# A change to a kernel

A Trainium2 kernel in Tile. Each change is traced through the code before it is run; then its result is given, and at the end why.

## The inputs

From the reference program:

~~~python
D_MODEL = 1024
BATCH = 1
SEQ = 256
DEPTH = 2
MEM_LEN = 256
DA_HEADS = 8
DA_HEAD_DIM = 64
DA_V_DIM = 2 * DA_HEAD_DIM
DA_WIDTH = DA_HEADS * DA_V_DIM
QK_WIDTH = DA_HEADS * 2 * DA_HEAD_DIM
LAMBDA_INIT_SCALE = 0.1
CONV_WIDTH = 512
CONV_K = 3
MEM_HEADS = 4
MEM_HEAD_DIM = 128
MEM_WIDTH = MEM_HEADS * MEM_HEAD_DIM
N_BRANCH = 3
ROPE_THETA = 10000.0
Q_BLOCK = 128
N_EXPERTS = 16
N_GROUPS = 4
EXPERTS_PER_GROUP = N_EXPERTS // N_GROUPS
TOP_K = 2
D_FF_EXPERT = 512
EXPERT_BLOCK = 128
LN_EPS = 1e-5
RMS_EPS = 1e-5
DEEPNORM_ALPHA = (2 * DEPTH) ** 0.25
DEEPNORM_BETA = (8 * DEPTH) ** -0.25
IN_SIZES = (QK_WIDTH, QK_WIDTH, DA_WIDTH, CONV_WIDTH, CONV_WIDTH, CONV_WIDTH, MEM_WIDTH, N_BRANCH * D_MODEL)
IN_COLS = sum(IN_SIZES)
IN_SPLITS = tuple(sum(IN_SIZES[:i + 1]) for i in range(len(IN_SIZES) - 1))
kernel_name = 'hybrid_diffattn_shortconv_memxattn_grouped_moe'
~~~

The reference program's inputs, by name, type and shape:

~~~text
x: float32 [1, 256, 1024]
mem: float32 [1, 256, 1024]
positions: int32 [1, 256]
w_in: float32 [2, 1024, 8192]
lambda_q1: float32 [2, 64]
lambda_k1: float32 [2, 64]
lambda_q2: float32 [2, 64]
lambda_k2: float32 [2, 64]
diff_subln_g: float32 [2, 128]
conv_w: float32 [2, 3, 512]
w_mem_kv: float32 [2, 1024, 1024]
w_br_attn: float32 [2, 1024, 1024]
w_br_conv: float32 [2, 512, 1024]
w_br_mem: float32 [2, 512, 1024]
w_out: float32 [2, 1024, 1024]
ln1_g: float32 [2, 1024]
ln1_b: float32 [2, 1024]
ln2_g: float32 [2, 1024]
ln2_b: float32 [2, 1024]
w_router: float32 [1024, 16]
router_bias: float32 [16]
w_exp_gate: float32 [2, 16, 1024, 512]
w_exp_up: float32 [2, 16, 1024, 512]
w_exp_down: float32 [2, 16, 512, 1024]
~~~

## The kernel

This version passes the check below.

~~~python
import math
from contextlib import ExitStack, nullcontext
import numpy as np
import concourse.bass as bass
import concourse.tile as tile
from concourse import mybir
from concourse.bass import ds
from concourse._compat import with_exitstack
F32 = mybir.dt.float32
F32R = mybir.dt.float32r
BF = mybir.dt.bfloat16
I32 = mybir.dt.int32
AF = mybir.ActivationFunctionType
OP = mybir.AluOpType
AX = mybir.AxisListType
PE = mybir.EngineType.PE
D = 1024
S = 256
DEPTH = 2
H = 8
KD = D // 128
E = 16
EG = 4
CAP = 64
FF = 512
ALPHA = (2 * DEPTH) ** 0.25
EPS = 1e-5
NEG = -1.0e30
LAM = [0.8 - 0.6 * math.exp(-0.3 * l) for l in range(DEPTH)]
TWO_PI = 2.0 * math.pi
C1 = 6.28125
C2 = float(np.float32(math.floor((TWO_PI - C1) * 2 ** 20) / 2 ** 20))
C3 = float(np.float32(TWO_PI - C1 - C2))
MAGIC = 12582912.0
REV = (0, 0, 0, 1)
WARM = 20
WARM2 = 0
FILL = 20700
NU = 5
BETWEEN = 3
AHEAD = 8
MORE = 3
STEADY = 9
HL_BUFS = 6
S_BUFS = 12
X_BUFS = 3
L_BUFS = 15
@with_exitstack
def trunk(ctx: ExitStack, tc: tile.TileContext, x, mem, positions, w_in, lq1, lk1, lq2, lk2, subln, conv_w,
          w_kv, w_ba, w_bc, w_bm, w_out, ln1_g, ln1_b, ln2_g, ln2_b, w_router, r_bias, w_eg, w_eu, w_ed,
          cst, out):
    nc = tc.nc
    const = ctx.enter_context(tc.tile_pool(name="const", bufs=1))
    sb = ctx.enter_context(tc.tile_pool(name="sb", bufs=1))
    ps = ctx.enter_context(tc.tile_pool(name="ps", bufs=1, space=bass.MemoryType.PSUM))
    ctx.enter_context(tc.manual_schedule(engines={PE}))
    def bank(shape, tag="g", dtype=F32):
        return ps.tile(shape, dtype, name="ps_" + tag, tag=tag, bufs=4)
    def big(shape, dtype, name):
        return sb.tile(shape, dtype, name=name, tag="L", bufs=L_BUFS)
    def small(shape, dtype, name):
        return sb.tile(shape, dtype, name=name, tag="S", bufs=S_BUFS)
    def other(shape, dtype, name):
        return sb.tile(shape, dtype, name=name, tag="X", bufs=X_BUFS)
    def row_bcast(src, n):
        return bass.AP(tensor=src.tensor, offset=src.offset, ap=[[0, 128], [1, n]])
    def ws(w, c0):
        return [((slice(0, 8),), w[:, c0:c0 + 256].rearrange("(k p) n -> p k n", p=128))], (8, 256)
    def mv(w, r0, c0):
        return [((slice(0, 4),), w[r0:r0 + 512, c0:c0 + 512].rearrange("(k p) n -> p k n", p=128))], (4, 512)
    def proj_tiles(w, p):
        return [([((slice(0, 4),), w[2 * p + i].rearrange("(p k) n -> p k n", p=128)[:, h * 4:h * 4 + 4, :])], (4, 512))
                for h in range(2) for i in range(2)]
    def down_tiles(w, p):
        return [([((slice(0, 2),), w[2 * p + i].rearrange("(p k) n -> p k n", p=128)[:, h * 2:h * 2 + 2, :])], (2, 1024))
                for h in range(2) for i in range(2)]
    def rows(w, r0):
        return [((slice(0, 2),), w[r0:r0 + 256, :].rearrange("(k p) n -> p k n", p=128))], (2, 1024)
    plan = []
    def plan_mem(l):
        plan.extend([ws(w_kv[l], 0), ws(w_kv[l], 256), mv(w_kv[l], 0, 512), mv(w_kv[l], 512, 512)])
    for l in range(DEPTH):
        wi = w_in[l]
        plan_mem(l)
        for p in range(4):
            plan += [ws(wi, p * 256), ws(wi, 1024 + p * 256)]
            if p % 2 == 0:
                c = 2048 + (p // 2) * 512
                plan += [mv(wi, 0, c), mv(wi, 512, c)]
        plan += [ws(wi, 4608), ws(wi, 4864)]
        for j in range(2):
            plan += [ws(wi, 4096 + j * 256), ws(wi, 3584 + j * 256), ws(wi, 3072 + j * 256)]
        for j in range(4):
            c = j * 256
            plan += [ws(wi, 5120 + i * 1024 + c) for i in range(3)]
            if 0 < j < 3:
                plan.append(rows(w_out[l], c - 256))
            plan.append(ws(w_ba[l], c))
            plan.append(([((slice(0, 4),), w_bc[l][:, c:c + 256].rearrange("(k p) n -> p k n", p=128)),
                          ((slice(4, 8),), w_bm[l][:, c:c + 256].rearrange("(k p) n -> p k n", p=128))],
                         (8, 256)))
        plan += [rows(w_out[l], 512), rows(w_out[l], 768)]
        plan += proj_tiles(w_eg[l], 0) + proj_tiles(w_eu[l], 0)
        for p in range(E // 2):
            if p + 1 < E // 2:
                plan += proj_tiles(w_eg[l], p + 1)
            plan += down_tiles(w_ed[l], p)
            if p + 1 < E // 2:
                plan += proj_tiles(w_eu[l], p + 1)
    raws = {}
    state = {"fetched": 0, "taken": 0, "ahead": AHEAD}
    def fetch():
        i = state["fetched"]
        if i >= len(plan):
            return
        state["fetched"] = i + 1
        parts, (a, b) = plan[i][:2]
        t = sb.tile([128, a, b], F32, name="raw", tag="L", bufs=L_BUFS)
        for (sl,), src in parts:
            nc.sync.dma_start(t[:, sl, :], src)
        raws[i] = t
    def ahead(n=None):
        if n is not None:
            state["ahead"] = n
        while state["fetched"] < min(len(plan), state["taken"] + state["ahead"]):
            fetch()
    def after(ins):
        return tc.issue_after(ins.ins) if ins is not None else nullcontext()
    halves, ready = [], []
    def pump(n=1):
        while n > 0:
            if not halves:
                i = state["taken"]
                if i == len(plan):
                    return
                state["taken"] = i + 1
                raw = raws.pop(i)
                a, b = plan[i][1]
                for h in range(2):
                    if (a, b) == (8, 256):
                        halves.append((raw[:, :, h * 128:(h + 1) * 128], [128, 8, 128]))
                    else:
                        halves.append((raw[:, h * (a // 2):(h + 1) * (a // 2), :], [128, a // 2, b]))
            src, shape = halves.pop(0)
            hi = sb.tile(shape, F32R, name="hi", tag="hi", bufs=HL_BUFS)
            lo = sb.tile(shape, F32R, name="lo", tag="lo", bufs=HL_BUFS)
            with after(state.get("act")):
                nc.scalar.activation(hi, src, AF.Copy)
            with after(state.get("dve")):
                nc.vector.tensor_tensor(lo, src, hi.bitcast(F32), op=OP.subtract)
            ready.append((hi, lo))
            n -= 1
            if not halves:
                ahead()
    def whole():
        assert not halves and not ready
        i = state["taken"]
        state["taken"] = i + 1
        ahead()
        return raws.pop(i)
    def use():
        if not ready:
            pump()
        return ready.pop(0)
    def take():
        return use(), use()
    def split(hi, lo, src, scale=None):
        if scale is None:
            return (nc.scalar.activation(hi, src, AF.Copy),
                    nc.vector.tensor_tensor(lo, src, hi.bitcast(F32), op=OP.subtract))
        nc.scalar.activation(hi, src, AF.Copy, scale=scale)
        nc.vector.scalar_tensor_tensor(lo, src, scale, hi.bitcast(F32), op0=OP.mult, op1=OP.subtract)
    mm = nc.tensor.matmul
    def ws_block(dst, w, act, k0=0, n=8):
        (wh, wl), (ah, al) = w, act
        for k in range(n):
            mm(dst, wh[:, k0 + k, :], ah[:, k, :], start=(k == 0), stop=False)
            mm(dst, wh[:, k0 + k, :], al[:, k, :], start=False, stop=False)
        for k in range(n):
            mm(dst, wl[:, k0 + k, :], ah[:, k, :], start=False, stop=(k == n - 1))
    ones = const.tile([128, 128], F32, name="ones")
    jp = const.tile([128, 128], I32, name="jp")
    nc.gpsimd.iota(jp, pattern=[[1, 128]], base=0, channel_multiplier=-1)
    mts = {}
    def load_mem(l, eng):
        mt = big([128, 2, D], F32, "mt")
        for t in range(2):
            eng.dma_start(mt[:, t, :], mem[0, t * 128:(t + 1) * 128, :])
        mts[l] = mt
    load_mem(0, nc.sync)
    fetch()
    fetch()
    xt = big([128, 2, D], F32, "xt")
    for t in range(2):
        nc.sync.dma_start(xt[:, t, :], x[0, t * 128:(t + 1) * 128, :])
    ahead()
    posi = small([128, S], I32, "posi")
    nc.scalar.dma_start(posi, row_bcast(positions[0], S))
    cc = const.tile([128, 2], F32, name="cc")
    nc.scalar.dma_start(cc, cst)
    prow = small([62, 128], F32, "prow")
    r0 = 0
    for a, n in ((subln, DEPTH), (conv_w.rearrange("l i (b p) -> (l i b) p", p=128), 12 * DEPTH),
                 (ln1_g.rearrange("l (k p) -> (l k) p", p=128), KD * DEPTH),
                 (ln1_b.rearrange("l (k p) -> (l k) p", p=128), KD * DEPTH),
                 (lq1, 1), (lk1, 1), (lq2, 1), (lk2, 1)):
        src = a if n > 1 else bass.AP(tensor=a.tensor, offset=a.offset, ap=[[128, 1], [1, 128]])
        nc.gpsimd.dma_start(prow[r0:r0 + n, :], src)
        r0 += n
    wr_raw = small([128, KD, E], F32, "wr_raw")
    nc.gpsimd.dma_start(wr_raw, w_router.rearrange("(k p) e -> p k e", p=128))
    rb = const.tile([128, E], F32, name="rb")
    nc.gpsimd.dma_start(rb, row_bcast(r_bias, E))
    i64 = const.tile([128, CAP], F32, name="i64")
    nc.gpsimd.iota(i64, pattern=[[1, CAP]], base=1, channel_multiplier=0, allow_small_or_imprecise_dtypes=True)
    dec16 = const.tile([128, E], F32, name="dec16")
    nc.gpsimd.iota(dec16, pattern=[[-1, E]], base=E, channel_multiplier=0, allow_small_or_imprecise_dtypes=True)
    ident = const.tile([128, 128], F32, name="ident")
    nc.vector.tensor_scalar(ident, jp, 0.0, None, op0=OP.is_equal)
    identb = const.tile([128, 128], BF, name="identb")
    nc.vector.tensor_copy(identb, ident)
    before = const.tile([128, 128], BF, name="before")
    nc.vector.tensor_scalar(before, jp, 0.0, None, op0=OP.is_gt)
    cmask = const.tile([128, 128], F32, name="cmask")
    nc.vector.tensor_scalar(cmask, jp, 0.0, NEG, op0=OP.is_gt, op1=OP.mult)
    onesb = const.tile([128, 128], BF, name="onesb")
    nc.vector.memset(onesb, 1.0)
    nc.gpsimd.memset(ones, 1.0)
    mhalf = const.tile([128, 4], F32, name="mhalf")
    nc.gpsimd.memset(mhalf, -0.5)
    cmask2 = cmask[:, None, :].to_broadcast([128, 2, 128])
    def transposed(src):
        th, tl = big([128, KD, S], F32R, "th"), big([128, KD, S], F32R, "tl")
        for k in range(0, KD, 2):
            b = bank([128, 2, S])
            for a in range(2):
                for t in range(2):
                    nc.tensor.transpose(b[:, a, t * 128:(t + 1) * 128],
                                        src[:, t, (k + a) * 128:(k + a + 1) * 128], ident)
            state["last"] = split(th[:, k:k + 2, :], tl[:, k:k + 2, :], b)
        return th, tl
    def gain_shift(g, b):
        gb = big([128, 2, D], F32, "gb")
        nc.gpsimd.dma_start(gb[:, 0, :], row_bcast(g, D))
        nc.gpsimd.dma_start(gb[:, 1, :], row_bcast(b, D))
        return gb
    def rsqrt(v):
        nc.gpsimd.tensor_scalar(v, v, EPS, None, op0=OP.add)
        nc.gpsimd.tensor_tensor(v, v, mhalf[:, 0:1], op=OP.pow)
    def residual(xt, acc, st, t):
        sm = sb.tile([128, 2], F32, name="rsum", bufs=2)
        nm, rstd = st[:, 0, t:t + 1], st[:, 1, t:t + 1]
        for c in range(2):
            v = xt[:, t, c * 512:(c + 1) * 512]
            nc.vector.scalar_tensor_tensor(v, v, ALPHA, acc[c], op0=OP.mult, op1=OP.add, accum_out=sm[:, c:c + 1])
        nc.vector.tensor_scalar(nm, sm[:, 0:1], sm[:, 1:2], -1.0 / D, op0=OP.add, op1=OP.mult)
        sq = small([128, D], BF, "sqx")
        nc.scalar.activation(sq, xt[:, t, :], AF.Square, bias=nm, accum_out=rstd)
        nc.gpsimd.tensor_scalar(rstd, rstd, 1.0 / D, EPS, op0=OP.mult, op1=OP.add)
        nc.gpsimd.tensor_tensor(rstd, rstd, mhalf[:, 0:1], op=OP.pow)
    def normalise(dst, src, st, gb, t, step=D):
        nc.vector.scalar_tensor_tensor(dst[:, t, :], src[:, t, :], st[:, 0, t:t + 1], gb[:, 0, :],
                                       op0=OP.add, op1=OP.mult)
        for c in range(0, D, step):
            v, b = dst[:, t, c:c + step], gb[:, 1, c:c + step]
            nc.vector.scalar_tensor_tensor(v, v, st[:, 1, t:t + 1], b, op0=OP.mult, op1=OP.add)
    kv = {}
    def mem_units(l):
        act = mT.pop(l)
        km = [small([128, 2, S], F32, "km") for _ in range(2)]
        vm = [small([128, 512], F32, "vm") for _ in range(2)]
        kv[l] = km, vm
        for j in range(2):
            b = bank([128, 2, S])
            w = take()
            for i in range(2):
                ws_block(b[:, i, :], w[i], act)
                yield 2600
            nc.scalar.activation(km[j], b, AF.Copy)
        yield from mv_units(act, vm)
    def mv_units(act, dsts):
        ah, al = act
        b = [bank([128, 512]) for _ in range(2)]
        for i in range(2):
            w = take()
            for h in range(2):
                wh, wl = w[h]
                for a, ww in ((ah, wh), (al, wh), (ah, wl)):
                    for kk in range(2):
                        k = 4 * i + 2 * h + kk
                        for t in range(2):
                            mm(b[t], a[:, k, t * 128:(t + 1) * 128], ww[:, kk, :],
                               start=(k == 0 and a is ah and ww is wh),
                               stop=(k == KD - 1 and ww is wl))
                yield 2600
        for t in range(2):
            nc.scalar.activation(dsts[t], b[t], AF.Copy)
    mT = {0: transposed(mts.pop(0))}
    state["act"], state["dve"] = state["last"]
    units = mem_units(0)
    for _ in range(NU):
        next(units)
    state["act"] = state["dve"] = None
    xT = transposed(xt)
    for _ in units:
        pass
    posf = small([128, S], F32, "posf")
    nc.vector.tensor_copy(posf, posi)
    ang = small([128, S], F32, "ang")
    nc.vector.tensor_scalar(ang, posf, cc[:, 0:1], None, op0=OP.mult)
    rope = {}
    for name, quarter in (("sin", 0.0), ("cos", 0.25)):
        n = small([128, S], F32, "n")
        nc.vector.tensor_scalar(n, ang, 1.0 / TWO_PI, quarter, op0=OP.mult, op1=OP.add)
        nc.vector.tensor_scalar(n, n, MAGIC, None, op0=OP.add)
        nc.vector.tensor_scalar(n, n, MAGIC, None, op0=OP.subtract)
        r = small([128, S], F32, "r")
        nc.vector.scalar_tensor_tensor(r, n, -C1, ang, op0=OP.mult, op1=OP.add)
        nc.vector.scalar_tensor_tensor(r, n, -C2, r, op0=OP.mult, op1=OP.add)
        nc.vector.scalar_tensor_tensor(r, n, -C3, r, op0=OP.mult, op1=OP.add)
        if quarter:
            nc.vector.tensor_scalar(r, r, math.pi / 2, None, op0=OP.add)
        nc.vector.tensor_scalar(n, r, math.pi, -TWO_PI, op0=OP.is_gt, op1=OP.mult)
        nc.vector.tensor_add(r, r, n)
        nc.vector.tensor_scalar(n, r, -math.pi, TWO_PI, op0=OP.is_lt, op1=OP.mult)
        nc.vector.tensor_add(r, r, n)
        nc.vector.tensor_scalar(r, r, 3.1415925, -3.1415925, op0=OP.min, op1=OP.max)
        tab = const.tile([128, S], F32, name=name)
        if quarter:
            nc.scalar.activation(tab, r, AF.Sin)
        else:
            nc.scalar.activation(tab, r, AF.Sin, scale=cc[:, 1:2])
        rope[name] = tab
    cosb = rope["cos"][:, None, :].to_broadcast([128, 2, S])
    sinb = rope["sin"][:, None, :].to_broadcast([128, 2, S])
    par, wr = {}, []
    def columns():
        b = bank([128, 62])
        nc.tensor.transpose(b, prow, ident[0:62, 0:62])
        pcol = const.tile([128, 62], F32, name="pcol")
        nc.vector.tensor_copy(pcol, b)
        lpr = const.tile([128, 2], F32, name="lpr")
        nc.vector.tensor_mul(lpr, pcol[:, 58:62:2], pcol[:, 59:62:2])
        par["cw"] = pcol[:, 2:26].rearrange("p (l i b) -> p l i b", l=DEPTH, i=3)
        gcol = pcol[:, 26:58].rearrange("p (a l k) -> p a l k", a=2, l=DEPTH)
        wbs = small([128, 2, DEPTH, E], F32, "wbs")
        for l in range(DEPTH):
            wg, wb = const.tile([128, KD, E], F32, name=f"wr{l}"), small([128, KD, E], F32, "wb")
            nc.vector.tensor_mul(wg, wr_raw, gcol[:, 0, l, :, None].to_broadcast([128, KD, E]))
            nc.vector.tensor_mul(wb, wr_raw, gcol[:, 1, l, :, None].to_broadcast([128, KD, E]))
            for i, w in enumerate((wg, wb)):
                nc.vector.tensor_reduce(wbs[:, i, l, :], w.rearrange("p k e -> p e k"), axis=AX.X, op=OP.add)
            wr.append(wg)
        par["subs"] = const.tile([128, DEPTH], F32, name="subs")
        for l in range(DEPTH):
            nc.vector.tensor_scalar(par["subs"][:, l:l + 1], pcol[:, l:l + 1], 1.0 - LAM[l], None, op0=OP.mult)
        return lpr, wbs
    def sums(lpr, wbs):
        lexp = const.tile([128, 2, DEPTH], F32, name="lexp")
        for l in range(DEPTH):
            b = bank([128, 2])
            mm(b, ones[64 * l:64 * l + 64, :], lpr[64 * l:64 * l + 64, :], start=True, stop=True)
            nc.scalar.activation(lexp[:, :, l], b, AF.Exp)
        nlam = par["nlam"] = const.tile([128, DEPTH], F32, name="nlam")
        nc.vector.tensor_sub(nlam, lexp[:, 1, :], lexp[:, 0, :])
        for l in range(DEPTH):
            nc.vector.tensor_scalar(nlam[:, l:l + 1], nlam[:, l:l + 1], -LAM[l], None, op0=OP.add)
        b = bank([128, 2, DEPTH, E])
        mm(b, ones, wbs, start=True, stop=True)
        wsum = par["wsum"] = const.tile([128, DEPTH, E], F32, name="wsum")
        nc.scalar.activation(wsum, b[:, 0], AF.Copy)
        bw = par["bw"] = const.tile([128, DEPTH, E], F32, name="bw")
        nc.vector.tensor_tensor(bw, b[:, 1], rb[:, None, :].to_broadcast([128, DEPTH, E]), op=OP.add)
    def proj(l, xT, qk, vt, br, late2):
        def one():
            b = bank([128, 2, S])
            w = take()
            for i in range(2):
                ws_block(b[:, i, :], w[i], xT)
                yield 2600
            return b
        for p in range(4):
            for nm in ("q", "k"):
                b = yield from one()
                sw = other([128, 2, S], F32, "sw")
                for o in (0, 64):
                    nc.scalar.activation(sw[o:o + 32], b[o + 32:o + 64], AF.Copy)
                    nc.scalar.activation(sw[o + 32:o + 64], b[o:o + 32], AF.Copy)
                r = small([128, 2, S], F32, nm)
                nc.vector.tensor_mul(r, b, cosb)
                nc.vector.tensor_mul(sw, sw, sinb)
                nc.vector.tensor_add(r, r, sw)
                qk[p, nm] = r
            if p % 2 == 0:
                c = (p // 2) * 512
                yield from mv_units(xT, [vt[:, t, c:c + 512] for t in range(2)])
                qk[p // 2, "v"] = True
        qm = [small([128, 2, S], F32, "qm") for _ in range(2)]
        for j in range(2):
            b = yield from one()
            nc.scalar.activation(qm[j], b, AF.Copy)
        br["qm"] = qm
        for j in range(2):
            b = yield from one()
            cu = small([128, 2, S], F32, "cu")
            nc.scalar.activation(cu, b, AF.Copy)
            b = yield from one()
            z = small([128, 2, S], F32, "z")
            nc.vector.tensor_mul(z, b, cu)
            y = small([128, 2, S], F32, "y")
            for i in range(2):
                c = [par["cw"][:, l, tap, 2 * j + i:2 * j + i + 1] for tap in range(3)]
                nc.vector.tensor_scalar(y[:, i, :], z[:, i, :], c[2], None, op0=OP.mult)
                for sh, w in ((1, c[1]), (2, c[0])):
                    nc.vector.scalar_tensor_tensor(y[:, i, sh:], z[:, i, :S - sh], w, y[:, i, sh:],
                                                   op0=OP.mult, op1=OP.add)
            b = yield from one()
            nc.vector.tensor_mul(y, b, y)
            late2()
            ych, ycl = br["c"]
            split(ych[:, 2 * j:2 * j + 2, :], ycl[:, 2 * j:2 * j + 2, :], y)
    def softmax_parts(b, width, scale, n=2):
        st = sb.tile([128, 3, 2], F32, name="smm", bufs=4)
        nc.vector.tensor_reduce(st[:, 0, :n], b, axis=AX.X, op=OP.max)
        nc.vector.tensor_scalar(st[:, 0, :n], st[:, 0, :n], -scale, None, op0=OP.mult)
        p = small([128, n, width], F32, "p")
        for c in range(n):
            nc.scalar.activation(p[:, c, :], b[:, c, :], AF.Exp, scale=scale, bias=st[:, 0, c:c + 1],
                                 accum_out=st[:, 1, c:c + 1])
        nc.vector.reciprocal(st[:, 2, :n], st[:, 1, :n])
        return p, st[:, 2, :]
    def attention(l, p, qk, vt, yT, fill, values):
        q, k = qk.pop((p, "q")), qk.pop((p, "k"))
        probs = {}
        segs = ((0, 128), (128, 384))
        for h in range(2):
            st = sb.tile([128, 3, 2, 2], F32, name="sm", bufs=4)
            bs = [bank([128, 384], "acc") for _ in range(2)]
            for qb in range(2):
                for c in range(2):
                    r = slice(64 * c, 64 * c + 64)
                    mm(bs[c][:, segs[qb][0]:segs[qb][1]], q[r, h, qb * 128:(qb + 1) * 128],
                       k[r, h, 0:128 * (qb + 1)], start=True, stop=True)
            pr = []
            for c in range(2):
                d = bs[c].rearrange("p (a b) -> p a b", b=128)[:, 0:3:2, :]
                nc.vector.tensor_add(d, d, cmask2)
                for qb in range(2):
                    nc.vector.tensor_reduce(st[:, 0, c, qb:qb + 1], bs[c][:, segs[qb][0]:segs[qb][1]],
                                            axis=AX.X, op=OP.max)
            nc.vector.tensor_scalar(st[:, 0], st[:, 0], -0.125, None, op0=OP.mult)
            for c in range(2):
                e = small([128, 384], F32, "p")
                for qb in range(2):
                    sl = slice(*segs[qb])
                    nc.scalar.activation(e[:, sl], bs[c][:, sl], AF.Exp, scale=0.125,
                                         bias=st[:, 0, c, qb:qb + 1], accum_out=st[:, 1, c, qb:qb + 1])
                pr.append(e)
            nc.vector.reciprocal(st[:, 2], st[:, 1])
            nc.vector.tensor_scalar(st[:, 2, 1], st[:, 2, 1], par["nlam"][:, l:l + 1], None, op0=OP.mult)
            for qb in range(2):
                sl = slice(*segs[qb])
                nc.vector.tensor_scalar(pr[1][:, sl], pr[1][:, sl], st[:, 2, 1, qb:qb + 1], None, op0=OP.mult)
                nc.vector.scalar_tensor_tensor(pr[0][:, sl], pr[0][:, sl], st[:, 2, 0, qb:qb + 1], pr[1][:, sl],
                                               op0=OP.mult, op1=OP.add)
            probs[h] = pr[0]
        fill(6000)
        aT = []
        for h in range(2):
            b = bank([128, 3, 128], "acc")
            for i in range(3):
                nc.tensor.transpose(b[:, i, :], probs[h][:, i * 128:(i + 1) * 128], ident)
            a = small([128, 3, 128], F32, "aT")
            nc.scalar.activation(a, b, AF.Copy)
            aT.append(a)
        fill(2600)
        values(p // 2)
        o = bank([128, 2, 2, 128], "acc")
        for h in range(2):
            c = (2 * p + h) * 128
            a = aT[h]
            mm(o[:, h, 0, :], a[:, 0, :], vt[:, 0, c:c + 128], start=True, stop=True)
            mm(o[:, h, 1, :], a[:, 1, :], vt[:, 0, c:c + 128], start=True, stop=False)
            mm(o[:, h, 1, :], a[:, 2, :], vt[:, 1, c:c + 128], start=False, stop=True)
        sq = small([128, 128], F32, "sq")
        ss = sb.tile([128, 2, 2], F32, name="ss", bufs=2)
        for h in range(2):
            for qb in range(2):
                nc.scalar.activation(sq, o[:, h, qb, :], AF.Square, scale=128.0 ** -0.5,
                                     accum_out=ss[:, h, qb:qb + 1])
        ss4 = ss.rearrange("p a b -> p (a b)")
        nc.gpsimd.tensor_scalar(ss4, ss4, EPS, None, op0=OP.add)
        nc.gpsimd.tensor_tensor(ss4, ss4, mhalf, op=OP.pow)
        on = small([128, 2, 2, 128], F32, "on")
        nc.vector.tensor_mul(on, o, ss[:, :, :, None].to_broadcast([128, 2, 2, 128]))
        fill(2600)
        b = bank([128, 2, S], "acc")
        for h in range(2):
            for qb in range(2):
                nc.tensor.transpose(b[:, h, qb * 128:(qb + 1) * 128], on[:, h, qb, :], ident)
        split(yT[0][:, 2 * p:2 * p + 2, :], yT[1][:, 2 * p:2 * p + 2, :], b, par["subs"][:, l:l + 1])
    def mem_attention(l, br, fill, late2):
        km, vm = kv.pop(l)
        qm = br["qm"]
        for h0 in (0, 2):
            probs = []
            for h in (h0, h0 + 1):
                b = bank([128, 2, S], "acc")
                for qb in range(2):
                    mm(b[:, qb, :], qm[h // 2][:, h % 2, qb * 128:(qb + 1) * 128], km[h // 2][:, h % 2, :], start=True, stop=True)
                pr, rc = softmax_parts(b, S, 128.0 ** -0.5)
                for qb in range(2):
                    nc.vector.tensor_scalar(pr[:, qb, :], pr[:, qb, :], rc[:, qb:qb + 1], None, op0=OP.mult)
                probs.append(pr)
            fill(5200)
            pT = []
            for i in range(2):
                b = bank([128, 2, S], "acc")
                for qb in range(2):
                    for m in range(2):
                        nc.tensor.transpose(b[:, m, qb * 128:(qb + 1) * 128],
                                            probs[i][:, qb, m * 128:(m + 1) * 128], ident)
                a = small([128, 2, S], F32, "pT")
                nc.scalar.activation(a, b, AF.Copy)
                pT.append(a)
            fill(2600)
            b = bank([128, 2, S], "acc")
            for i in range(2):
                h = h0 + i
                for m in range(2):
                    mm(b[:, i, :], vm[m][:, h * 128:(h + 1) * 128], pT[i][:, m, :], start=(m == 0), stop=(m == 1))
            late2()
            ymh, yml = br["m"]
            split(ymh[:, h0:h0 + 2, :], yml[:, h0:h0 + 2, :], b)
    def mixers(l, xT, done):
        qk, br = {}, {}
        vt = big([128, 2, D], F32, "vt")
        yT = []
        def late():
            yT.extend([big([128, KD, S], F32R, "yh"), big([128, KD, S], F32R, "yl")])
        def late2():
            if "c" in br:
                return
            ch, cl = big([128, KD, S], F32R, "ch"), big([128, KD, S], F32R, "cl")
            br["c"] = ch[:, 0:4, :], cl[:, 0:4, :]
            br["m"] = ch[:, 4:8, :], cl[:, 4:8, :]
        gen = proj(l, xT, qk, vt, br, late2)
        def fill(ns):
            while ns > 0:
                try:
                    ns -= next(gen)
                except StopIteration:
                    return
        def values(i):
            while (i, "v") not in qk:
                next(gen)
        for p in range(4):
            if not par:
                fill(5000)
                args = columns()
                fill(5000)
                sums(*args)
            while (p, "k") not in qk:
                next(gen)
            fill(2600)
            if p == 0:
                late()
            attention(l, p, qk, vt, yT, fill, values)
        while "qm" not in br:
            next(gen)
        mem_attention(l, br, fill, late2)
        for _ in gen:
            pass
        acc = None
        def out_proj(j):
            nonlocal acc
            if acc is None:
                acc = [[bank([128, 512], "acc") for _ in range(2)] for _ in range(2)]
            js = j if isinstance(j, tuple) else (j,)
            steps = []
            for j in js:
                w = take()
                m = ms[j]
                steps += [(j, i, a, ww) for i in range(2)
                          for a, ww in ((m[0], w[i][0]), (m[1], w[i][0]), (m[0], w[i][1]))]
            n = len(steps)
            for g in (range(2),) if len(js) == 1 else ((0,), (1,)):
                for s, (j, i, a, ww) in enumerate(steps):
                    for t in g:
                        for c in range(2):
                            mm(acc[t][c], a[:, i, t * 128:(t + 1) * 128], ww[:, 0, c * 512:(c + 1) * 512],
                               start=(j == 0 and s == 0), stop=(j == 3 and s == n - 1))
                    if len(js) > 1 and s == (n - 1, BETWEEN)[g[0]]:
                        done(g[0] and 2, acc)
                if len(js) > 1 and g[0]:
                    done(1, acc)
        ms = []
        for j in range(4):
            tg = []
            for i in range(3):
                b = bank([128, 2, S])
                w = take()
                for h in range(2):
                    ws_block(b[:, h, :], w[h], xT)
                t = small([128, 2, S], F32, "tg")
                nc.scalar.activation(t, b, AF.Tanh, scale=0.5)
                tg.append(t)
            if 0 < j < 3:
                out_proj(j - 1)
            prods = [bank([128, 2, S])]
            w = take()
            for h in range(2):
                ws_block(prods[0][:, h, :], w[h], yT)
            w = take()
            for i, k0 in ((0, 0), (1, 4)):
                b = bank([128, 2, S])
                for h in range(2):
                    ws_block(b[:, h, :], w[h], br["c" if i == 0 else "m"], k0, 4)
                prods.append(b)
            for i in range(3):
                nc.vector.scalar_tensor_tensor(tg[i], tg[i], 1.0, prods[i], op0=OP.add, op1=OP.mult)
                if i:
                    nc.vector.tensor_add(tg[0], tg[0], tg[i])
            mh = small([128, 2, S], F32R, "mh")
            ml = small([128, 2, S], F32R, "ml")
            split(mh, ml, tg[0], 0.5)
            ms.append((mh, ml))
        ahead(AHEAD + MORE)
        out_proj((2, 3))
        return acc
    def turn(xt, t, copies):
        rT = []
        for k in range(0, KD, 4):
            b = bank([128, 4, 128])
            for i in range(4):
                nc.tensor.transpose(b[:, i, :], xt[:, t, (k + i) * 128:(k + i + 1) * 128], ident)
            r = other([128, 4, 128], F32, "rT")
            if copies[k // 4]:
                nc.vector.tensor_copy(r, b)
            else:
                nc.scalar.activation(r, b, AF.Copy)
            rT.append(r)
        return rT
    def scores(l, rT, lt, t):
        b = bank([E, 128])
        for k in range(KD):
            mm(b, wr[l][:, k, :], rT[k // 4][:, k % 4, :], start=(k == 0), stop=(k == KD - 1))
        return nc.scalar.activation(lt[:, t * 128:(t + 1) * 128], b, AF.Copy)
    def route(l, lt, st):
        def rt(shape, name, dtype=F32):
            return sb.tile(shape, dtype, name=name)
        nm, rstd = st[:, 0, :], st[:, 1, :]
        b2 = bank([128, 2, E])
        for t in range(2):
            nc.tensor.transpose(b2[:, t, :], lt[:, t * 128:(t + 1) * 128], ident[0:E, 0:E])
        warm(WARM)
        sh = [128, 2, E]
        v = nc.vector
        lg, l2, key, asb, gw = rt(sh, "lg"), rt(sh, "l2"), rt(sh, "key"), rt(sh, "asb", BF), rt(sh, "gw")
        og = rt([128, 2, 4], "og")
        mx = rt([128, 6, 2], "mx")
        col = lambda i, t: mx[:, i, t:t + 1]
        T = range(2)
        for t in T:
            v.scalar_tensor_tensor(lg[:, t], par["wsum"][:, l, :], nm[:, t:t + 1], b2[:, t, :], op0=OP.mult, op1=OP.add)
        for t in T:
            v.scalar_tensor_tensor(lg[:, t], lg[:, t], rstd[:, t:t + 1], par["bw"][:, l, :], op0=OP.mult, op1=OP.add)
        oh = [rt(sh, f"oh{i}") for i in range(2)]
        def first_of_max(src, i, dst):
            v.tensor_reduce(mx[:, i, :], src, axis=AX.X, op=OP.max)
            for t in T:
                v.scalar_tensor_tensor(key[:, t], src[:, t], col(i, t), dec16, op0=OP.is_equal, op1=OP.mult)
            v.tensor_reduce(mx[:, 2 + i, :], key, axis=AX.X, op=OP.max)
            for t in T:
                v.tensor_scalar(dst[:, t], key[:, t], col(2 + i, t), None, op0=OP.is_equal)
        first_of_max(lg, 0, oh[0])
        v.tensor_reduce(og.rearrange("p t g -> p (t g)"), oh[0].rearrange("p t (g e) -> p (t g) e", g=4),
                        axis=AX.X, op=OP.max)
        v.scalar_tensor_tensor(l2, oh[0], NEG, lg, op0=OP.mult, op1=OP.add)
        v.tensor_scalar(og, og, 1.0, -NEG, op0=OP.subtract, op1=OP.mult)
        v.tensor_tensor(l2.rearrange("p t (g e) -> p (t g) e", g=4), l2.rearrange("p t (g e) -> p (t g) e", g=4),
                        og.rearrange("p t g -> p (t g)")[:, :, None].to_broadcast([128, 8, 4]), op=OP.add)
        first_of_max(l2, 1, oh[1])
        v.tensor_add(asb, oh[0], oh[1])
        b = bank([128, 3, E])
        mm(b[:, 0, :], before, asb[:, 0, :], start=True, stop=True)
        mm(b[:, 1, :], onesb, asb[:, 0, :], start=True, stop=False)
        mm(b[:, 1, :], before, asb[:, 1, :], start=False, stop=True)
        mm(b[:, 2, :], onesb, asb[:, 0, :], start=True, stop=False)
        mm(b[:, 2, :], onesb, asb[:, 1, :], start=False, stop=True)
        slot = rt(sh, "slot")
        v.scalar_tensor_tensor(slot, b[:, 0:2, :], 1.0, asb, op0=OP.add, op1=OP.mult)
        warm(WARM2)
        yield slot
        cnti = rt([128, 1], "cnti", I32)
        v.tensor_reduce(cnti, b[:, 2, :], axis=AX.X, op=OP.max)
        g = nc.gpsimd
        w2, w1 = mx[:, 4, :], mx[:, 5, :]
        g.tensor_tensor(w2, mx[:, 1, :], mx[:, 0, :], op=OP.subtract)
        nc.scalar.activation(w2, w2, AF.Exp)
        g.tensor_scalar(w1, w2, 1.0, None, op0=OP.add)
        v.reciprocal(w1, w1)
        g.tensor_tensor(w2, w2, w1, op=OP.mult)
        gx, rem = rt(sh, "gx"), rt(sh, "rem")
        g.tensor_tensor(gw, oh[0], w1[:, :, None].to_broadcast(sh), op=OP.mult)
        g.tensor_tensor(rem, oh[1], w2[:, :, None].to_broadcast(sh), op=OP.mult)
        g.tensor_tensor(gw, gw, rem, op=OP.add)
        gp = rt([128, 2, E, 3], "gp", BF)
        g.tensor_copy(gp[:, :, :, 0], gw)
        g.tensor_tensor(rem, gw, gp[:, :, :, 0], op=OP.subtract)
        g.tensor_copy(gp[:, :, :, 1], rem)
        g.tensor_tensor(rem, rem, gp[:, :, :, 1], op=OP.subtract)
        g.tensor_copy(gp[:, :, :, 2], rem)
        g.tensor_scalar(gx, slot, CAP + 0.5, 1.0 / ALPHA, op0=OP.is_ge, op1=OP.mult)
        g.tensor_tensor(gx, gx, gw, op=OP.mult)
        yield gx, gp, cnti
    def overflow(l, xt, gx):
        xf = big([128, KD, S], F32, "xf")
        for k in range(0, KD, 2):
            b = bank([128, 2, S])
            for a in range(2):
                for t in range(2):
                    nc.tensor.transpose(b[:, a, t * 128:(t + 1) * 128],
                                        xt[:, t, (k + a) * 128:(k + a + 1) * 128], ident)
            nc.vector.tensor_copy(xf[:, k:k + 2, :], b)
        with tc.For_i(0, E, 1) as e:
            pr = []
            for w in (w_eg[l], w_eu[l]):
                b = [bank([128, FF]) for _ in range(2)]
                for k in range(KD):
                    wt = other([128, FF], F32, "wt")
                    nc.sync.dma_start(wt, w[ds(e, 1), k * 128:(k + 1) * 128, :].rearrange("o p n -> p (o n)"))
                    for t in range(2):
                        mm(b[t], xf[:, k, t * 128:(t + 1) * 128], wt, start=(k == 0), stop=(k == KD - 1))
                pr.append(b)
            hs = []
            for t in range(2):
                hx = other([128, FF], F32, "hx")
                nc.scalar.activation(hx, pr[0][t], AF.Silu)
                nc.vector.tensor_mul(hx, pr[1][t], hx)
                hs.append(hx)
            hT = big([128, 4, S], F32, "hTx")
            for t in range(2):
                b = bank([128, 4, 128])
                for f in range(4):
                    nc.tensor.transpose(b[:, f, :], hs[t][:, f * 128:(f + 1) * 128], ident)
                nc.vector.tensor_copy(hT[:, :, t * 128:(t + 1) * 128], b)
            for c in range(2):
                b = [bank([128, 512]) for _ in range(2)]
                for f in range(4):
                    wt = other([128, 512], F32, "wt")
                    nc.sync.dma_start(wt, w_ed[l][ds(e, 1), f * 128:(f + 1) * 128, c * 512:(c + 1) * 512]
                                      .rearrange("o p n -> p (o n)"))
                    for t in range(2):
                        mm(b[t], hT[:, f, t * 128:(t + 1) * 128], wt, start=(f == 0), stop=(f == 3))
                for t in range(2):
                    v = xt[:, t, c * 512:(c + 1) * 512]
                    nc.vector.scalar_tensor_tensor(v, b[t], gx[:, t, ds(e, 1)], v, op0=OP.mult, op1=OP.add)
    def warm(n):
        if n:
            b = bank([128, 4, 128])
            for _ in range(n):
                for i in range(4):
                    mm(b[:, i, :], identb, onesb, start=True, stop=True)
    def moe(l, xt, lt, st, gb):
        routing = route(l, lt, st)
        slot = next(routing)
        xh, xl = big([128, 2, D], F32R, "xh"), big([128, 2, D], F32R, "xl")
        def turned(a, t):
            return a[:, t, :].rearrange("q (k p) -> q p k", k=KD)
        for t in range(2):
            normalise(xt, xt, st, gb, t)
            nc.scalar.activation(turned(xh, t), xt[:, t, :], AF.Copy)
            nc.vector.tensor_tensor(turned(xl, t), xt[:, t, :], turned(xh, t).bitcast(F32), op=OP.subtract)
        PF, XG, CT, GS = {}, {}, {}, {}
        def places(g):
            pf = small([128, 2, EG, CAP], F32R, "pf")
            ins = nc.vector.tensor_tensor(pf, i64[:, None, None, :].to_broadcast([128, 2, EG, CAP]),
                                          slot[:, :, g * EG:(g + 1) * EG, None].to_broadcast([128, 2, EG, CAP]),
                                          op=OP.is_equal)
            if g == 0:
                state["dve"] = ins
            PF[g] = pf
        def gather(g):
            xg = XG[g] = big([128, KD, EG * CAP], F32, "xg")
            pf = PF[g]
            for k in range(0, KD, 2):
                b = bank([128, 2, EG * CAP])
                for a in range(2):
                    yield
                    for i, xs in enumerate((xh, xl)):
                        for t in range(2):
                            mm(b[:, a], xs[:, t, (k + a) * 128:(k + a + 1) * 128], pf[:, t],
                               start=(i == 0 and t == 0), stop=(i == 1 and t == 1))
                if k % 4:
                    nc.vector.tensor_copy(xg[:, k:k + 2], b)
                else:
                    nc.scalar.activation(xg[:, k:k + 2], b, AF.Copy)
        def scatter_maps(g):
            pd = small([128, 2, 2, 2 * CAP], BF, "pd")
            nc.scalar.activation(pd, PF[g].bitcast(F32).rearrange("p t (i e) s -> p t i (e s)", i=2), AF.Copy)
            yield
            b = bank([128, 2, 2, 4])
            for i in range(2):
                for t in range(2):
                    e = g * EG + 2 * i
                    mm(b[:, i, :, 0:3], pd[:, t, i], gp[:, t, e:e + 2, :], start=(t == 0), stop=(t == 1))
            gs = sb.tile([128, 2], F32, name="gs", bufs=2)
            for j in range(2):
                r = slice(j * CAP, (j + 1) * CAP)
                nc.vector.tensor_reduce(gs[r], b[r, :, j, 0:3], axis=AX.X, op=OP.add)
            GS[g] = gs
            yield
            b = bank([128, 2, S])
            for i in range(2):
                for t in range(2):
                    mm(b[:, i, t * 128:(t + 1) * 128], pd[:, t, i], identb, start=True, stop=True)
            CT[g] = small([128, 2, S], F32R, "ct")
            nc.scalar.activation(CT[g], b, AF.Copy)
        def group(g):
            places(g)
            yield from gather(g)
            yield from scatter_maps(g)
            yield
        state["ahead"] = STEADY
        prep = group(0)
        next(prep)
        gx, gp, cnti = next(routing)
        next(routing, None)
        for _ in range(KD):
            next(prep)
        acc = [[bank([128, 512], "acc") for _ in range(2)] for _ in range(2)]
        state["act"] = state["dve"] = None
        both = (slice(0, CAP), slice(CAP, 2 * CAP))
        def project(p, mid=None):
            b = bank([128, FF])
            xg, c = XG[p // 2], (p % 2) * 2 * CAP
            for h in range(2):
                w = whole(), whole()
                for kk in range(4):
                    k = 4 * h + kk
                    for i in range(2):
                        mm(b[both[i]], xg[:, k, c + i * CAP:c + (i + 1) * CAP], w[i][:, kk, :],
                           start=(k == 0), stop=(k == KD - 1))
                if h == 0 and mid:
                    mid()
            return b
        def silu(b):
            r = small([128, FF], F32, "gate")
            nc.scalar.activation(r, b, AF.Silu)
            return r
        def gated(p, u, g):
            h = small([128, 4, 128], F32, "h")
            nc.vector.scalar_tensor_tensor(h.rearrange("q f p -> q p f"), u.rearrange("q (p f) -> q p f", f=4),
                                           GS[p // 2][:, p % 2:p % 2 + 1], g.rearrange("q (p f) -> q p f", f=4),
                                           op0=OP.mult, op1=OP.mult)
            return h
        def hidden(h):
            b = bank([128, 4, 128])
            for f in range(4):
                nc.tensor.transpose(b[:, f, :], h[:, f, :], ident)
            hT = small([128, 4, 128], F32, "hT")
            nc.scalar.activation(hT[:, 0:2], b[:, 0:2], AF.Copy)
            nc.vector.tensor_copy(hT[:, 2:4], b[:, 2:4])
            return hT
        def down(h):
            bs = [bank([128, 512]) for _ in range(2)]
            for j in range(2):
                w = whole(), whole()
                for c in range(2):
                    for f in range(2):
                        for i in range(2):
                            mm(bs[c][both[i]], h[:, 2 * j + f, both[i]], w[i][:, f, c * 512:(c + 1) * 512],
                               start=(j == 0 and f == 0), stop=(j == 1 and f == 1))
            ys = []
            for b in bs:
                yh, yl = small([128, 512], F32R, "yh"), small([128, 512], F32R, "yl")
                split(yh, yl, b)
                ys.append((yh, yl))
            return ys
        def combine(p, ys, cs=(0, 1)):
            ct = CT[p // 2]
            for t in range(2):
                for c in cs:
                    for i in range(2):
                        mm(acc[t][c], ct[:, p % 2, t * 128:(t + 1) * 128], ys[c][i],
                           start=(p == 0 and i == 0), stop=(p == E // 2 - 1 and i == 1))
        def steps(n):
            for _ in range(n):
                next(prep, None)
        last = E // 2 - 1
        g = silu(project(0))
        for _ in prep:
            pass
        u = project(0)
        pend = None
        for p in range(last + 1):
            h = gated(p, u, g)
            if p % 2 == 0 and p // 2 + 1 < E // EG:
                prep = group(p // 2 + 1)
            if p == last - 1:
                xt = big([128, 2, D], F32, "xt")
                for t in range(2):
                    nc.vector.tensor_tensor(xt[:, t, :], turned(xl, t).bitcast(F32), turned(xh, t).bitcast(F32),
                                            op=OP.add)
                if l + 1 < DEPTH:
                    load_mem(l + 1, nc.gpsimd)
            hT = []
            if p < last:
                steps(4)
                g = silu(project(p + 1, lambda: hT.append(hidden(h))))
            else:
                if l + 1 < DEPTH:
                    mT[l + 1] = transposed(mts.pop(l + 1))
                hT.append(hidden(h))
            if pend is not None:
                combine(*pend)
            steps(4)
            pend = p, down(hT[0])
            steps(4)
            if p < last:
                u = project(p + 1)
            else:
                most = nc.values_load(cnti[0:1, 0:1], min_val=0, max_val=S)
                with tc.If(most > CAP):
                    overflow(l, xt, gx)
        for c in range(2):
            combine(*pend, (c,))
        return xt, acc
    for l in range(DEPTH):
        gb, rT, st = [], [], sb.tile([128, 2, 2], F32, name="lnst", bufs=2)
        lt = small([E, S], F32, "lt")
        def done(t, acc):
            if t == 0:
                gb.append(gain_shift(ln1_g[l], ln1_b[l]))
            if t == 2:
                rT.append(turn(xt, 0, REV[0:2]))
                return
            residual(xt, acc[t], st, t)
            if t == 1:
                scores(l, rT[0], lt, 0)
                rT.append(turn(xt, 1, REV[2:4]))
                state["act"] = scores(l, rT[1], lt, 1)
        mixers(l, xT, done)
        xt, acc = moe(l, xt, lt, st, gb[0])
        last = l + 1 == DEPTH
        gb, st = gain_shift(ln2_g[l], ln2_b[l]), sb.tile([128, 2, 2], F32, name="lnst", bufs=2)
        for t in range(2):
            residual(xt, acc[t], st, t)
        src, xt = xt, big([128, 2, D], F32, "xt")
        for t in range(2):
            normalise(xt, src, st, gb, t, 512 if last else D)
            if last:
                for c in range(2):
                    sl = slice(c * 512, (c + 1) * 512)
                    (nc.sync, nc.scalar)[c].dma_start(out[0, t * 128:(t + 1) * 128, sl], xt[:, t, sl])
        if not last:
            units = mem_units(l + 1)
            ns = 0
            while ns < FILL:
                ns += next(units)
            xT = transposed(xt)
            for _ in units:
                pass
_INS = ['x', 'mem', 'positions', 'w_in', 'lambda_q1', 'lambda_k1', 'lambda_q2', 'lambda_k2', 'diff_subln_g',
        'conv_w', 'w_mem_kv', 'w_br_attn', 'w_br_conv', 'w_br_mem', 'w_out', 'ln1_g', 'ln1_b', 'ln2_g', 'ln2_b',
        'w_router', 'router_bias', 'w_exp_gate', 'w_exp_up', 'w_exp_down']
def _consts():
    inv = (10000.0 ** (-np.arange(0, 64, 2, dtype=np.float64) / 64)).astype(np.float32)
    sign = np.where((np.arange(128) // 32) % 2 == 0, -1.0, 1.0).astype(np.float32)
    return np.stack([np.tile(inv, 4), sign], axis=1)
def kernel(**inputs):
    import concourse.bacc as bacc
    from concourse.bass_utils import run_bass_kernel_spmd
    nc = bacc.Bacc("TRN2", target_bir_lowering=False, num_devices=1)
    arrays, args = {}, []
    for name in _INS:
        a = np.ascontiguousarray(inputs[name])
        arrays["in_" + name] = a
        args.append(nc.dram_tensor("in_" + name, a.shape, mybir.dt.from_np(a.dtype), kind="ExternalInput").ap())
    arrays["consts"] = _consts()
    args.append(nc.dram_tensor("consts", arrays["consts"].shape, F32, kind="ExternalInput").ap())
    args.append(nc.dram_tensor("out_0", (1, S, D), F32, kind="ExternalOutput").ap())
    with tile.TileContext(nc) as tc:
        trunk(tc, *args)
    r = run_bass_kernel_spmd(nc, [arrays], core_ids=[0])
    return r.results[0]["out_0"]
~~~

## The check

Each version is built for the chip and then run in the instruction-level simulator with its race detector on. The run must end, and the outputs must be finite and agree with the reference within bounds. A version can fail by a data race, a semaphore race, a deadlock, NaN or inf, wrong values, a read of memory that it has not written, or a refusal by the build. The simulator fills memory that was never written with NaN and refuses most reads of bytes that still belong to an earlier tile. Tile gives a tile its slot at its first write; tiles of one tag take their slots in the order in which the code first writes them, while other ready work may be reordered; a deadlock over slots is found when the kernel is built.

## Change 1, to the kernel above

~~~diff
--- before.py
+++ after.py
@@ -38,13 +38,13 @@
 FILL = 20700
 NU = 5
 BETWEEN = 3
-AHEAD = 8
-MORE = 3
-STEADY = 9
-HL_BUFS = 6
+AHEAD = 7
+LATE = 13
+EARLY = 8
+STEADY = 13
 S_BUFS = 12
 X_BUFS = 3
-L_BUFS = 15
+L_BUFS = 19
 @with_exitstack
 def trunk(ctx: ExitStack, tc: tile.TileContext, x, mem, positions, w_in, lq1, lk1, lq2, lk2, subln, conv_w,
           w_kv, w_ba, w_bc, w_bm, w_out, ln1_g, ln1_b, ln2_g, ln2_b, w_router, r_bias, w_eg, w_eu, w_ed,
@@ -142,8 +142,8 @@
                     else:
                         halves.append((raw[:, h * (a // 2):(h + 1) * (a // 2), :], [128, a // 2, b]))
             src, shape = halves.pop(0)
-            hi = sb.tile(shape, F32R, name="hi", tag="hi", bufs=HL_BUFS)
-            lo = sb.tile(shape, F32R, name="lo", tag="lo", bufs=HL_BUFS)
+            both = sb.tile([128, 2] + shape[1:], F32R, name="hl", tag="L", bufs=L_BUFS)
+            hi, lo = both[:, 0], both[:, 1]
             with after(state.get("act")):
                 nc.scalar.activation(hi, src, AF.Copy)
             with after(state.get("dve")):
@@ -625,7 +625,7 @@
             ml = small([128, 2, S], F32R, "ml")
             split(mh, ml, tg[0], 0.5)
             ms.append((mh, ml))
-        ahead(AHEAD + MORE)
+        ahead(LATE)
         out_proj((2, 3))
         return acc
     def turn(xt, t, copies):
@@ -782,7 +782,7 @@
                 state["dve"] = ins
             PF[g] = pf
         def gather(g):
-            xg = XG[g] = big([128, KD, EG * CAP], F32, "xg")
+            xg = XG[g] = sb.tile([128, KD, EG * CAP], F32, name="xg", tag="G", bufs=2)
             pf = PF[g]
             for k in range(0, KD, 2):
                 b = bank([128, 2, EG * CAP])
@@ -899,6 +899,7 @@
             if p % 2 == 0 and p // 2 + 1 < E // EG:
                 prep = group(p // 2 + 1)
             if p == last - 1:
+                state["ahead"] = EARLY
                 xt = big([128, 2, D], F32, "xt")
                 for t in range(2):
                     nc.vector.tensor_tensor(xt[:, t, :], turned(xl, t).bitcast(F32), turned(xh, t).bitcast(F32),
~~~

### Trace

1. The diff, hunk by hunk.
 - Constants: `AHEAD` 8→7, `LATE = 13` and `EARLY = 8` are new, `STEADY` 9→13, `L_BUFS` 15→19. `MORE` and `HL_BUFS` go.
 - `pump`: the tags "hi" and "lo" (6 slots each) go. One tile `both` of `[128, 2] + shape[1:]` in tag "L" replaces them, with `hi, lo = both[:, 0], both[:, 1]`.
 - `mixers`: `ahead(AHEAD + MORE)` (11) becomes `ahead(LATE)` (13).
 - `gather`: `xg` moves from tag "L" to a new tag "G" with 2 slots.
 - `moe`, at `p == last - 1`: `state["ahead"] = EARLY`.

2. Names. `MORE` had one use, in `ahead(AHEAD + MORE)`, and `HL_BUFS` two, both in `pump`; all are replaced. The `both` tuple of slices in `moe` lives in another function, so `pump`'s local `both` does not shadow it. Closed.

3. Space. An L slot is 2·1024·4 = 8192 bytes. The old hi and lo were 8·128·4 = 4096 bytes each, 12 slots, 49152 bytes. Before: 15·8192 + 49152 = 172032. After: 19·8192 = 155648, plus G at 2·8·256·4 = 16384, which is 172032. `both` is 2·8·128·4 = 8192 bytes, so it does not widen L; the forms `[128,2,2,512]` and `[128,2,1,1024]` give 8192 as well. The total is unchanged to the byte.

4. Views and operands. `shape[1:]` is a list, so the concatenation yields a four-dimensional shape. `both[:, 0]` is `[128, 8, 128]`, `[128, 2, 512]` or `[128, 1, 1024]`, exactly what `wh[:, k0 + k, :]`, `ww[:, kk, :]` and `ww[:, 0, c * 512:...]` index. `hi.bitcast(F32)` now acts on a view, a form `turned(xh, t).bitcast(F32)` also takes. ScalarE writes hi in F32R, VectorE writes lo in F32R; both halves are written before the matmuls read them. The two writers touch disjoint bytes, and the lo writer reads hi, so it is ordered behind it.

5. Can L run out of slots, now that weights pass through it? First writes follow code order, and PE runs in code order, so an allocation is stuck only if 19 tiles already live have uses later in the code. Live counts follow.
 - A `take()` with n raws held: the first half allocates one tile while the source raw is still live, the second another (n + 2), then the raw dies and `ahead()` fetches one (again n + 2). `pump` runs only on demand through `use`, so `ready` holds no stock.
 - Start: mt, xt, 7 raws = 9; th and tl make 11. After `NU = 5` steps the generator stops inside `mv_units` at i=0, h=0 with two weight halves live; `transposed(xt)` then gives mem th/tl 2 + xt 1 + xT 2 + 7 + 2 = 14.

6. Layer 0 mixers: xT 2, xt 1, vt 1, yh/yl 2, ch/cl 2 make 8; with 7 raws and 2 halves, 17. Each `w` is finished before the next `take()` in `one`, in `mv_units` and in the branch loop, so two halves is the ceiling there. `out_proj(0)` and `out_proj(1)` also take one `w` at a time.

7. The tail: `ahead(LATE)`. By then xT, vt, yT, ch and cl have had their last reads; `ms` sits in tag S. Live: xt + 13 raws = 14. `out_proj((2, 3))` takes both weights before any matmul, since `steps` gathers them: after j=2, 13 + 2 + 1 = 16; after j=3, 13 + 4 + 1 = 18. With g = (0,), at s = n-1, `done(0, acc)` calls `gain_shift`, which allocates gb while g = (1,) still needs all four halves: 19. That is exactly `L_BUFS`. Is another L tile allocated before the halves die? `turn` uses X, `residual` uses S, `scores` uses PSUM and lt in S. None is. The count reaches 19 and does not pass it.

8. `moe` opening: the halves are dead; 13 raws + xt + gb + xh + xl = 17. After `normalise` and the turned copies, old xt and gb die: 15. `whole()` fetches before its popped raw is read, so `w = whole(), whole()` holds 13 + 2 raws, plus xh/xl = 17. `down` does the same, also 17. The assert `not halves and not ready` holds, since the four taken halves were both popped.

9. p = 6: `EARLY` only stops fetching. Live when the new xt is written: 13 raws + xh + xl + xt = 16; are xh and xl still wanted by a gather? Group 3 starts at p = 4 and is drained by its three `steps(4)` (8 yields of gather, 2 of scatter_maps, 1 of group), so no. After the adds xh/xl die; mt makes 13 + 1 + 1 = 15. The `project(7)` takes lower the raws towards 8. At p = 7: 8 + xt + mt + th + tl = 12, two popped raws in `down` make at most 13 once mt is dead. `overflow` adds xf and hTx: 8 + xt + 2 + 2 = 13.

10. The look-ahead stays 8 into layer 1, as nothing sets it back to 7. Between layers: mT 2, src, new xt, gb and 8 raws = 13; the memory units with xT: 8 + 2 + 1 + 2 + 2 = 15. Mixers: 8 + 8 + 2 = 18, under 19. The tail in layer 1 sets 13 again and repeats the 19 of step 7, as no memory activations remain live. At p = 6 of the last layer the plan's length bounds fetching.

11. Tag G. At p = 2g, `group(g + 1)` writes XG[g+1] while XG[g] is read by `project`. XG[g-1] was last read by `project(2g - 1)`, the up pass at the end of iteration 2g-2. Two slots suffice: at p = 2, XG[2] takes XG[0]'s slot after `project(1)`, and at p = 4 XG[3] takes XG[1]'s. Group 0 of layer 1 reuses a finished slot in the same way.

12. Order and reuse. A raw or half that takes over a slot is ordered by Tile behind the earlier tile's readers. `after(state["act"])` and `after(state["dve"])` name instructions earlier in the code, so they add no backward edge. PSUM banks and matmul start/stop flags are untouched, as are the values computed.

13. Weighing: names, bytes, shapes and tag G close plainly. The riskiest access is the first write of gb in `done(0)` with 13 raws, four halves and xt held; `L_BUFS = 19` leaves it the last slot. The forecast is that the version builds, runs and agrees with the reference.

Verdict before the run: it passes the check (chance of passing: 88 in 100).

### Result

The version passed the check.

## Why change 1 passed

A near version deadlocked:

~~~text
DeadlockException: Deadlock detected!
Tile hl_3349 (needed by I-3350, InstActivation from kernel.py::148) is waiting for a slot of tag 'L' of pool 'sb' (bufs=19); all of that tag's slots are held by hl_3338, hl_3341, hl_3346, raw_2960, raw_3028, raw_3087, raw_3146, raw_3205, raw_3261, raw_3322, raw_3324, raw_3326, raw_3328, raw_3330, raw_3332, raw_3334, raw_3336, raw_3344, xt_76.
If the tiles on a line above must be live at the same time, raise bufs= for their tag or give some of them another tag.
  line 985, in kernel: with tile.TileContext(nc) as tc:
~~~

From that version to this one:

~~~diff
--- before.py
+++ after.py
@@ -40,7 +40,7 @@
 BETWEEN = 3
 AHEAD = 7
-LATE = 15
+LATE = 13
 EARLY = 8
-STEADY = 15
+STEADY = 13
 S_BUFS = 12
 X_BUFS = 3
~~~

The place nearest to breaking is `out_proj((2, 3))` after `ahead(LATE)`. Its loop over `js` calls `take()` for j=2 and j=3 before any matmul, because `steps` gathers both weights first. Both passes, g = (0,) and g = (1,), read all four `hl` tiles, and in PE's code order the second pass comes after the g = (0,) matmuls that read the fourth; so the four must be live together, and no matmul can free one earlier.

The source raw of j=3 is still live when the fourth half is written. With `LATE = 13` the count there is 13 raws, four halves and `xt`: 18 of `L_BUFS = 19`. The gain tile `gb` can then take the last slot.

The near version had `LATE = 15`. Its message lists 15 raws, `hl_3338`, `hl_3341`, `hl_3346` and `xt_76`: 19 holders, while `hl_3349` waits. The fourth half made 20. The first three halves wait for their last matmuls, in g = (1,), which in PE's code order come after the g = (0,) matmuls that read the fourth half, so none could be released. The message names the tag and the holders; that `hl_3349` is the second half of j=3 is read from the code, where no other place holds three halves while it writes another.

The deciding rule is in the code and the message: tiles of one tag that must be live together may not exceed its `bufs`. `STEADY` also differs, but it is set later, in `moe`, and the near build's message points to the earlier place.

On a chip. No chip run of this version is shown, and a pass in the simulator leaves that open.

The trace in hindsight. The forecast was right. Step 7 decided it: 13 + 4 + 1 = 18 at the fourth half, then 19 with `gb`. The near message, with 15 raws, three halves and `xt_76`, confirms that count of holders.

Step 5 is false in "at i=0, h=0 with two weight halves live". All matmuls of the h=0 half precede that yield, so only `w[1]` is still wanted; the sum is 13, not 14. Step 10 overcounts in the same way in "the memory units with xT: 8 + 2 + 1 + 2 + 2 = 15". With `FILL = 20700` the loop runs all eight yields of 2600, so every matmul on the memory activations and halves precedes `transposed(xt)`, and 8 raws, `xt` and xT make 11. The verdict depends on neither.

The result settles the space doubt of step 3 and the slot doubts of steps 6 to 11 for the built program. No step rested on left-out lines.

To carry over. When split weights move into the same slot tag as the prefetched raws, count that tag where one call takes several weights before its first matmul: raws including the source, all halves, and every long-lived tile against `bufs`.
